# Modulated trunk of a gated convolution layer and a bidirectional state-space layer

A Trainium2 kernel in Tile, and a series of changes to it. Each change is traced through the code, then its result is given.

The kernel keeps the eight feature tiles `x` in SBUF and forms every large product from weights and activations split into a high and a low part, accumulated by TensorE in PSUM. The first layer runs `ada_block`, `modulate` and a gated 31-tap convolution over 16 channel tiles, a layer norm and an output projection onto `x`. The second layer handles four head groups with generators: `phase_a` makes the convolved inputs, `phase_z` the gates, `phase_b` the forward and backward states and outputs, and `out2` the projection. `drive` and `rest` fix the order in which these generators are written into the program. Each tag has a fixed number of slots, and the framework derives all waits from the tiles that instructions read and write.

## The inputs

The reference program's inputs, by name, type and shape:

~~~text
x_prompt: float32 [1, 128, 1024]
x_sample: float32 [1, 512, 1024]
state_fwd: float32 [1, 1, 32, 64, 128]
state_bwd: float32 [1, 1, 32, 64, 128]
c: float32 [1, 1024]
c_ctx: float32 [1024]
ada_w: float32 [2, 1024, 3072]
ada_b: float32 [2, 3072]
norm_g: float32 [2, 1024]
conv_w_in: float32 [1, 1024, 6144]
conv_b_in: float32 [1, 6144]
conv_w_dw: float32 [1, 31, 2048]
conv_b_dw: float32 [1, 2048]
conv_ln_g: float32 [1, 2048]
conv_ln_b: float32 [1, 2048]
conv_w_out: float32 [1, 2048, 1024]
ssd_w_in: float32 [1, 1024, 5184]
ssd_w_conv: float32 [1, 5, 3072]
ssd_b_conv: float32 [1, 3072]
ssd_dt_bias_f: float32 [1, 32]
ssd_dt_bias_b: float32 [1, 32]
ssd_a_log_f: float32 [1, 32]
ssd_a_log_b: float32 [1, 32]
ssd_d: float32 [1, 32]
ssd_norm_g: float32 [1, 2048]
ssd_w_out: float32 [1, 2048, 1024]
final_norm_g: float32 [1024]
~~~

## The kernel

This version passes the check below.

~~~python
from contextlib import ExitStack
import concourse.bass as bass
import concourse.tile as tile
from concourse import mybir
from concourse._compat import with_exitstack
F32 = mybir.dt.float32
F32R = mybir.dt.float32r
I32 = mybir.dt.int32
AF = mybir.ActivationFunctionType
ALU = mybir.AluOpType
P = 128
NT = 640
NP = 128
HN = 320
KD = 8
EPS = 1e-6
CK = 31
NH = 32
NG = 4
PW = 642
_C = {}
_n = 0
for _name, _w in (
    ("ng0", 8), ("ng1", 8), ("fg", 8), ("b_in", 48), ("w_dw", 16 * CK), ("b_dw", 16),
    ("ln_g", 16), ("ln_b", 16), ("ada_b", 48), ("cond", 16), ("w_c", 24 * 5), ("b_c", 24),
    ("sn_g", 16), ("dtb", 1), ("alog", 1), ("sel", 2), ("eye", 128), ("d", 32),
):
    _C[_name] = (_n, _n + _w)
    _n += _w
NCST = _n
@with_exitstack
def trunk(ctx: ExitStack, tc: tile.TileContext, a: dict):
    nc = tc.nc
    PSUM = bass.MemoryType.PSUM
    gp = ctx.enter_context(tc.tile_pool(name="gp", bufs=1))
    dr = ctx.enter_context(tc.tile_pool(name="dr", bufs=1, space=bass.MemoryType.DRAM))
    V, S, G, T = nc.vector, nc.scalar, nc.gpsimd, nc.tensor
    cst = gp.tile([P, NCST], F32, name="cst")
    nc.sync.dma_start(out=cst, in_=a["cst"])
    def c(name, i=0, n=1):
        o = _C[name][0] + i
        return cst[:, o : o + n]
    eye = c("eye", 0, 128)
    ones = gp.tile([P, P], F32, name="ones")
    V.memset(ones, 1.0)
    epsb = gp.tile([P, 1], F32, name="epsb")
    V.memset(epsb, EPS)
    x = []
    for k in range(KD):
        t = gp.tile([P, NT], F32, name=f"x{k}")
        nc.sync.dma_start(out=t, in_=a["x"][:, k, :])
        x.append(t)
    def split_w(src, n, sub, pool=gp, bufs=(2, 3, 3)):
        wf = pool.tile([P, 1024], F32, tag="wf", bufs=bufs[0], name="wf")
        nc.sync.dma_start(out=wf[:, :n], in_=src)
        wh = pool.tile([P, 1024], F32R, tag="wh", bufs=bufs[1], name="wh")
        S.copy(out=wh[:, :n], in_=wf[:, :n])
        wl = pool.tile([P, 1024], F32R, tag="wl", bufs=bufs[2], name="wl")
        sub.tensor_sub(out=wl[:, :n], in0=wf[:, :n], in1=wh[:, :n].bitcast(F32))
        return wh, wl
    sc32 = gp.tile([P, KD, 2], F32, name="sc32")
    S.activation(out=sc32, in_=c("cond", 0, 16).rearrange("p (k c) -> p k c", c=2), func=AF.Silu)
    scr = gp.tile([P, KD, 4], F32R, name="scr")
    S.copy(out=scr[:, :, 0:2], in_=sc32)
    V.tensor_sub(out=scr[:, :, 2:4], in0=sc32, in1=scr[:, :, 0:2].bitcast(F32))
    mod = [gp.tile([P, 24, 2], F32, name=f"mod{l}") for l in range(2)]
    def ada_block(l, q, ptile, sub, **kw):
        ps = ptile("ada_ps")
        for kh in range(2):
            wh, wl = split_w(a["w_ada"][l, q, kh], 1024, sub, **kw)
            for k4 in range(4):
                k = kh * 4 + k4
                T.matmul(ps[0:4, 0:256], lhsT=scr[:, k, :], rhs=wh[:, k4 * 256 : k4 * 256 + 256], start=k == 0, stop=False)
                T.matmul(ps[0:4, 0:256], lhsT=scr[:, k, :], rhs=wl[:, k4 * 256 : k4 * 256 + 256], start=False, stop=k == 7)
        row = gp.tile([4, 256], F32, tag="ada_row", bufs=1, name="ada_row")
        V.tensor_copy(out=row, in_=ps[0:4, 0:256])
        ps2 = ptile("ada_ps2")
        for j in range(2):
            T.matmul(ps2[:, 2 * j : 2 * j + 2], lhsT=row[:, j * 128 : j * 128 + 128], rhs=c("sel", 0, 2)[0:4, :], start=True, stop=True)
        for j in range(2):
            V.tensor_scalar(out=mod[l][:, 2 * q + j, :], in0=ps2[:, 2 * j : 2 * j + 2], scalar1=c("ada_b", 24 * l + 2 * q + j), scalar2=None, op0=ALU.add)
    gsc = [gp.tile([P, KD, 2], F32, name=f"gsc{l}") for l in range(2)]
    def ada_scale(l, k):
        V.tensor_scalar(out=gsc[l][:, k, :], in0=mod[l][:, 8 + k, :], scalar1=1.0, scalar2=c(f"ng{l}", k), op0=ALU.add, op1=ALU.mult)
    def dense(ps, wh, wl, wcol, hi, lo, k, first, last):
        ws, wls = wh[:, wcol : wcol + 128], wl[:, wcol : wcol + 128]
        for n, (w, h) in enumerate(((ws, hi), (ws, lo), (wls, hi))):
            for b in range(2):
                T.matmul(ps[:, b, 0:HN], lhsT=w, rhs=h[:, b * HN : b * HN + HN], start=first and n == 0, stop=last and n == 2)
    EVEN = ((0, HN, 0), (HN, NT, 0))
    ODD = ((0, 384, 0), (384, NT, 128))
    def dense_all(ps, wh, wl, tiles, wofs, banks=EVEN):
        nk = len(tiles)
        for b, (t0, t1, at) in enumerate(banks):
            for k, (hi, lo) in enumerate(tiles):
                ws, wls = wh[:, wofs[k] : wofs[k] + 128], wl[:, wofs[k] : wofs[k] + 128]
                for n, (w, t) in enumerate(((ws, hi), (ws, lo), (wls, hi))):
                    T.matmul(ps[:, b, at : at + t1 - t0], lhsT=w, rhs=t[:, t0:t1], start=k == 0 and n == 0, stop=k == nk - 1 and n == 2)
    SEGS = ((0, slice(0, 64)), (1, slice(64, HN)))
    def halves(t):
        return t.rearrange("p (b n) -> p b n", b=2)
    def gated_residual(l, m, ps):
        for cd, sl in SEGS:
            xv = halves(x[m])[:, :, sl]
            V.scalar_tensor_tensor(out=xv, in0=ps[:, :, sl], scalar=mod[l][:, 16 + m, cd : cd + 1], in1=xv, op0=ALU.mult, op1=ALU.add)
    def rms_rstd(tiles, ptile, ttile):
        acc = ttile("rms_acc")
        S.activation(out=acc, in_=tiles[0], func=AF.Square)
        for k in range(1, KD):
            sq = ttile("rms_sq")
            S.activation(out=sq, in_=tiles[k], func=AF.Square)
            V.tensor_add(out=acc, in0=acc, in1=sq)
        rs = ttile("rms_rs")
        for b in range(2):
            ps = ptile("rms_ps")
            T.matmul(ps[:, 0:HN], lhsT=ones, rhs=acc[:, b * HN : b * HN + HN], start=True, stop=True)
            S.activation(out=rs[:, b * HN : b * HN + HN], in_=ps[:, 0:HN], func=AF.Sqrt, scale=1.0 / 1024, bias=epsb)
            V.reciprocal(out=rs[:, b * HN : b * HN + HN], in_=rs[:, b * HN : b * HN + HN])
        return rs
    def hbuf(name, dt=F32R):
        return gp.tile([P, NT], dt, tag="hT", bufs=16, name=name)
    def modulate(l, k, rs, ttile):
        t = ttile("modt")
        V.tensor_mul(out=t, in0=x[k], in1=rs)
        o = ttile("modo") if l else t
        for cd, sl in SEGS:
            tv = halves(t)[:, :, sl]
            ov = tv if l == 0 else halves(o[:, 0:NP] if cd == 0 else o[:, NP:NT])
            V.tensor_scalar(out=ov, in0=tv, scalar1=gsc[l][:, k, cd : cd + 1], scalar2=mod[l][:, k, cd : cd + 1], op0=ALU.mult, op1=ALU.add)
        hi, lo = hbuf("h_hi"), hbuf("h_lo")
        S.copy(out=hi, in_=o)
        V.tensor_sub(out=lo, in0=o, in1=hi.bitcast(F32))
        return hi, lo
    first = {}
    h = []
    pa_ctx = ExitStack()
    pp = pa_ctx.enter_context(tc.tile_pool(name="l0ps", bufs=1, space=PSUM))
    def pada(name):
        return pp.tile([P, 2, 512], F32, tag="mm", bufs=2, name=name)[:, 0, :]
    def mm(name):
        return pp.tile([P, 2, 512], F32, tag="mm", bufs=2, name=name)
    with tc.tile_pool(name="sp", bufs=1) as sp, tc.tile_pool(name="sps", bufs=1, space=PSUM) as sps:
        def pst(name):
            return sps.tile([P, 512], F32, tag="ada", bufs=4, name=name)
        def stt(name):
            return sp.tile([P, NT], F32, tag="st", bufs=6, name=name)
        rs0 = rms_rstd(x, pst, stt)
        first = [(g, mm(f"u{g}_")) for g in (16, 0)]
        wfirst = []
        for q in range(4):
            kw = dict(pool=sp, bufs=(4, 3, 3))
            ada_block(0, 4 + q, pst, V, **kw)
            ada_block(0, q, pst, V, **kw)
            if q == 0:
                wfirst = [split_w(a["w_in1"][g], 1024, G) for g, _ in first]
            for k in (2 * q, 2 * q + 1):
                ada_scale(0, k)
                h.append(modulate(0, k, rs0, stt))
                for (g, ps), (wh, wl) in zip(first, wfirst):
                    dense(ps, wh, wl, k * 128, *h[k], k, k == 0, k == 7)
    cvp = pa_ctx.enter_context(tc.tile_pool(name="cvps", bufs=1, space=PSUM))
    with tc.tile_pool(name="l0", bufs=1) as lp:
        def cs(name, dt=F32):
            return lp.tile([P, NT], dt, tag="cs", bufs=32, name=name)
        s1 = lp.tile([P, NT], F32, name="s1")
        s2 = lp.tile([P, NT], F32, name="s2")
        def in_tile(mt):
            ps = mm(f"u{mt}_")
            wh, wl = split_w(a["w_in1"][mt], 1024, G)
            dense_all(ps, wh, wl, h, [k * 128 for k in range(KD)])
            return ps
        cv = [None] * 16
        eb = []
        for i in range(4):
            t = lp.tile([P, 2, 30], F32, name=f"eb{i}")
            G.memset(t, 0.0)
            eb.append(t)
        def gate(i, psg, psa):
            sg = lp.tile([P, NT], F32, tag="tm", bufs=2, name="sg")
            S.activation(out=halves(sg), in_=psg[:, :, 0:HN], func=AF.Sigmoid, bias=c("b_in", 16 + i))
            v = lp.tile([P, NT], F32, tag="v", bufs=4, name="v")
            V.scalar_tensor_tensor(out=halves(v), in0=psa[:, :, 0:HN], scalar=c("b_in", i), in1=halves(sg), op0=ALU.add, op1=ALU.mult)
            return i, v
        def w_dw(i, tap):
            return c("w_dw", i * CK + tap)
        def rows(t):
            return t.rearrange("p (r w) -> p r w", w=64)
        def conv(items, npool):
            order = sorted((t for t in range(CK) if t != 15), key=lambda t: -abs(t - 15))
            late, taps = order[:npool], order[npool:]
            accs = [cvp.tile([P, 1024], F32, tag="cva", bufs=2, name="cva")[:, 0:NT] for _ in items]
            for (i, v), acc in zip(items, accs):
                S.activation(out=acc, in_=v, func=AF.Identity, scale=w_dw(i, 15), bias=c("b_dw", i))
            for tap in taps:
                d = tap - 15
                lo, hi = max(0, -d), min(64, 64 - d)
                for (i, v), acc in zip(items, accs):
                    V.scalar_tensor_tensor(out=rows(acc)[:, :, lo:hi], in0=rows(v)[:, :, lo + d : hi + d], scalar=w_dw(i, tap), in1=rows(acc)[:, :, lo:hi], op0=ALU.mult, op1=ALU.add)
            for (i, v), acc in zip(items, accs):
                out = cv[i]
                e = eb[i % 4]
                S.copy(out=e[:, 0, 14:29], in_=v[:, HN : HN + 15])
                S.copy(out=e[:, 1, 0:15], in_=v[:, 49:64])
                ea = e[:, :, :]
                win = bass.AP(tensor=ea.tensor, offset=ea.offset, ap=[list(ea.ap[0]), [30, 2], [1, 15], [1, 15]])
                wa = w_dw(i, 16)
                wv = bass.AP(tensor=wa.tensor, offset=wa.offset, ap=[list(wa.ap[0]), [-16, 2], [1, 15], [0, 15]])
                pr = lp.tile([P, 2, 15, 15], F32, tag="pr", bufs=1, name="seam")
                G.tensor_tensor(out=pr, in0=win, in1=wv, op=ALU.mult)
                for a0, a1, n in ((0, 8, 7), (0, 4, 4), (0, 2, 2), (0, 1, 1)):
                    G.tensor_add(out=pr[:, :, a0 : a0 + n, :], in0=pr[:, :, a0 : a0 + n, :], in1=pr[:, :, a1 : a1 + n, :])
                tps = []
                for tap in late:
                    d = tap - 15
                    lo, hi = max(0, -d), min(64, 64 - d)
                    tp = lp.tile([P, 10, 51], F32, tag="tp", bufs=3, name="tp")
                    S.activation(out=tp[:, :, 0 : hi - lo], in_=rows(v)[:, :, lo + d : hi + d], func=AF.Copy, scale=w_dw(i, tap))
                    tps.append((tp, lo, hi))
                S.copy(out=out, in_=acc)
                for tp, lo, hi in tps:
                    G.tensor_add(out=rows(out)[:, :, lo:hi], in0=rows(out)[:, :, lo:hi], in1=tp[:, :, 0 : hi - lo])
                oa = out[:, 49:64]
                seam = bass.AP(tensor=oa.tensor, offset=oa.offset, ap=[list(oa.ap[0]), [HN - 49, 2], [1, 15]])
                G.tensor_add(out=seam, in0=seam, in1=pr[:, :, 0, :])
        def ln_sums(i):
            out = cv[i]
            if i == 0:
                G.tensor_copy(out=s1, in_=out)
                S.activation(out=s2, in_=out, func=AF.Square)
            else:
                G.tensor_add(out=s1, in0=s1, in1=out)
                sq = lp.tile([P, NT], F32, tag="tm", bufs=2, name="sq")
                S.activation(out=sq, in_=out, func=AF.Square)
                G.tensor_add(out=s2, in0=s2, in1=sq)
        sz = [None] * 16
        def gated(i):
            if i == 0:
                psg, psa = first[0][1], first[1][1]
            else:
                psg, psa = in_tile(16 + i), in_tile(i)
            return gate(i, psg, psa)
        items = [gated(0), gated(1)]
        for i in range(16):
            if i < 14:
                items.append(gated(i + 2))
            cv[i] = cs(f"cv{i}")
            conv([items[i]], 4 if i < 14 else 0)
            if i % 2:
                for j in (i - 1, i):
                    ps = in_tile(32 + j)
                    sz[j] = cs(f"sz{j}")
                    S.activation(out=halves(sz[j]), in_=ps[:, :, 0:HN], func=AF.Silu, bias=c("b_in", 32 + j))
            ln_sums(i)
            if i % 4 == 3:
                ada_block(0, 8 + i // 4, pada, G)
        for q in range(8):
            ada_block(1, q, pada, V)
        for k in range(KD):
            ada_scale(1, k)
        mu = lp.tile([P, NT], F32, tag="tm", bufs=2, name="mu")
        rl = lp.tile([P, NT], F32, tag="tm", bufs=2, name="rl")
        for b in range(2):
            sl = slice(b * HN, b * HN + HN)
            p1 = pada("p1")
            T.matmul(p1[:, 0:HN], lhsT=ones, rhs=s1[:, sl], start=True, stop=True)
            p2 = pada("p2")
            T.matmul(p2[:, 0:HN], lhsT=ones, rhs=s2[:, sl], start=True, stop=True)
            S.mul(out=mu[:, sl], in_=p1[:, 0:HN], mul=1.0 / 2048)
            V.tensor_mul(out=rl[:, sl], in0=mu[:, sl], in1=mu[:, sl])
            V.scalar_tensor_tensor(out=rl[:, sl], in0=p2[:, 0:HN], scalar=1.0 / 2048, in1=rl[:, sl], op0=ALU.mult, op1=ALU.subtract)
            V.tensor_scalar(out=rl[:, sl], in0=rl[:, sl], scalar1=0.0, scalar2=None, op0=ALU.max)
            S.activation(out=rl[:, sl], in_=rl[:, sl], func=AF.Sqrt, bias=epsb)
            V.reciprocal(out=rl[:, sl], in_=rl[:, sl])
        yh, yl = [], []
        for i in range(16):
            t = cv[i]
            V.tensor_sub(out=t, in0=t, in1=mu)
            V.tensor_mul(out=t, in0=t, in1=rl)
            S.activation(out=t, in_=t, func=AF.Silu, scale=c("ln_g", i), bias=c("ln_b", i))
            G.tensor_mul(out=sz[i], in0=sz[i], in1=t)
            hi = hbuf("y_hi")
            S.copy(out=hi, in_=sz[i])
            lo = cs("y_lo", F32R)
            V.tensor_sub(out=lo, in0=sz[i], in1=hi.bitcast(F32))
            yh.append(hi)
            yl.append(lo)
        pa_ctx.close()
        po1 = pa_ctx.enter_context(tc.tile_pool(name="o1ps", bufs=1, space=PSUM))
        def mm(name):
            return po1.tile([P, 2, 512], F32, tag="mm", bufs=4, name=name)
        for pi, (m0, nm) in enumerate(((0, 3), (3, 3), (6, 2))):
            pss = [mm(f"o{m0 + j}_") for j in range(nm)]
            for kp in range(8):
                wh, wl = split_w(a[f"w_out1_{pi}"][kp], 2 * nm * 128, G)
                for k2 in range(2):
                    k = 2 * kp + k2
                    for j in range(nm):
                        dense(pss[j], wh, wl, (k2 * nm + j) * 128, yh[k], yl[k], k, k == 0, k == 15)
            for j in range(nm):
                m = m0 + j
                gated_residual(0, m, pss[j])
    pa_ctx.close()
    with tc.tile_pool(name="l1", bufs=1) as lp, tc.tile_pool(name="l1ps", bufs=1, space=PSUM) as pp:
        def pm(name):
            return pp.tile([P, 512], F32, tag="b", bufs=3, name=name)
        def mm(name):
            return pp.tile([P, 2, 512], F32, tag="mm", bufs=2, name=name)
        def t2k(name):
            return lp.tile([P, 656], F32, tag="t2k", bufs=3, name=name)
        def tnt(name):
            return t2k(name)[:, 0:NT]
        rs1 = rms_rstd(x, pm, tnt)
        h = [modulate(1, k, rs1, tnt) for k in range(KD)]
        if "dbg_x1" in a:
            for k in range(KD):
                nc.sync.dma_start(out=a["dbg_x1"][:, k, :], in_=x[k])
        def in_tile(name, src):
            ps = mm(name)
            wh, wl = split_w(src, 1024, V)
            dense_all(ps, wh, wl, h, [k * 128 for k in range(KD)], ODD)
            return ps
        for q in range(8, 12):
            ada_block(1, q, pm, V)
        msk = lp.tile([P, P], I32, name="msk")
        nc.sync.dma_start(out=msk, in_=a["msk"])
        R = slice(0, 64)
        cols1 = [lp.tile([P, P], F32, name=f"cols1_{ch}") for ch in range(5)]
        cols2 = [lp.tile([P, P], F32, name=f"cols2_{ch}") for ch in range(5)]
        decb = lp.tile([P, 64, 5], F32, name="decb")
        acd = dr.tile([64, NT], F32, name="acd")
        decd = dr.tile([64, 5], F32, name="decd")
        if True:
            pdt = in_tile("dt", a["w_dt"])
            def tr(name):
                if name in ("xr", "rp", "e", "q"):
                    return lp.tile([P, NT], F32, tag="yhl", bufs=4, name=name)
                return lp.tile([P, NT], F32, tag="gf", bufs=5, name=name)
            xr, rp, e, q, t, u = (tr(n) for n in ("xr", "rp", "e", "q", "t", "u"))
            xr, rp, e, q, t, u = (z[R, :] for z in (xr, rp, e, q, t, u))
            S.activation(out=xr[:, 0:NP], in_=pdt[R, 0, 0:NP], func=AF.Identity, bias=c("dtb")[R, :])
            S.activation(out=halves(xr[:, NP:NT]), in_=pdt[R, :, 128:384], func=AF.Identity, bias=c("dtb")[R, :])
            V.tensor_scalar(out=rp, in0=xr, scalar1=0.0, scalar2=None, op0=ALU.max)
            V.scalar_tensor_tensor(out=e, in0=xr, scalar=-1.0, in1=xr, op0=ALU.mult, op1=ALU.min)
            S.activation(out=e, in_=e, func=AF.Exp)
            V.tensor_scalar(out=q, in0=e, scalar1=2.0, scalar2=None, op0=ALU.add)
            V.reciprocal(out=q, in_=q)
            V.tensor_mul(out=t, in0=e, in1=q)
            V.tensor_mul(out=t, in0=t, in1=t)
            V.tensor_scalar(out=u, in0=t, scalar1=1.0 / 17, scalar2=None, op0=ALU.mult)
            for n in (15, 13, 11, 9, 7, 5, 3):
                V.scalar_tensor_tensor(out=u, in0=u, scalar=1.0 / n, in1=t, op0=ALU.add, op1=ALU.mult)
            V.tensor_scalar(out=u, in0=u, scalar1=1.0, scalar2=2.0, op0=ALU.add, op1=ALU.mult)
            V.tensor_mul(out=q, in0=q, in1=u)
            V.tensor_mul(out=e, in0=e, in1=q)
            V.tensor_add(out=e, in0=e, in1=rp)
            S.activation(out=u, in_=rp, func=AF.Exp, scale=-1.0)
            V.tensor_mul(out=u, in0=u, in1=q)
            V.tensor_add(out=u, in0=u, in1=rp)
            S.activation(out=u, in_=u, func=AF.Ln)
            V.scalar_tensor_tensor(out=u, in0=xr, scalar=0.0, in1=u, op0=ALU.min, op1=ALU.add)
            an = lp.tile([P, 1], F32, name="an")
            S.activation(out=an[R, :], in_=c("alog")[R, :], func=AF.Exp)
            V.tensor_scalar(out=q, in0=e, scalar1=an[R, :], scalar2=-1.0, op0=ALU.mult, op1=ALU.mult)
            V.memset(t, 1.0)
            t5 = t.rearrange("p (c l) -> p c l", l=128)
            V.memset(t5[0:32, :, 0:1], 0.0)
            V.memset(t5[32:64, :, 127:128], 0.0)
            ac = rp
            V.tensor_tensor_scan(out=ac[0:32, :], data0=t[0:32, :], data1=q[0:32, :], initial=0.0, op0=ALU.mult, op1=ALU.add)
            V.tensor_tensor_scan(out=ac[32:64, ::-1], data0=t[32:64, ::-1], data1=q[32:64, ::-1], initial=0.0, op0=ALU.mult, op1=ALU.add)
            nc.sync.dma_start(out=acd, in_=ac)
            stk1 = tr("stk1")
            stk2 = tr("stk2")
            V.tensor_sub(out=stk1[0:64, :], in0=ac, in1=u)
            ea = xr
            S.activation(out=ea, in_=ac, func=AF.Exp)
            V.tensor_copy(out=stk1[64:128, :], in_=ea)
            a5 = ac.rearrange("p (c l) -> p c l", l=128)
            w5 = t.rearrange("p (c l) -> p c l", l=128)
            V.tensor_sub(out=w5[0:32], in0=a5[0:32, :, 127:128].broadcast_to([32, 5, 128]), in1=a5[0:32])
            V.tensor_sub(out=w5[32:64], in0=a5[32:64, :, 0:1].broadcast_to([32, 5, 128]), in1=a5[32:64])
            S.activation(out=t, in_=t, func=AF.Exp)
            V.tensor_mul(out=stk2[0:64, :], in0=t, in1=e)
            V.tensor_copy(out=stk2[64:128, :], in_=e)
            e5 = ea.rearrange("p (c l) -> p c l", l=128)
            de = lp.tile([P, 5], F32, name="de")
            V.tensor_copy(out=de[0:32, :], in_=e5[0:32, :, 127])
            V.tensor_copy(out=de[32:64, :], in_=e5[32:64, :, 0])
            nc.sync.dma_start(out=decd, in_=de[0:64, :])
            nc.sync.dma_start(out=decb, in_=decd.unsqueeze(0).broadcast_to([P, 64, 5]))
            for ch in range(5):
                for stk, cols in ((stk1, cols1), (stk2, cols2)):
                    pt = pp.tile([P, 512], F32, tag="tr", bufs=1, name="pt")
                    T.transpose(pt[:, 0:128], stk[:, ch * 128 : ch * 128 + 128], eye)
                    S.copy(out=cols[ch], in_=pt[:, 0:128])
        up = []
        for i in range(2):
            t = lp.tile([P, 646], F32, name=f"up{i}")
            G.memset(t[:, 0:2], 0.0)
            G.memset(t[:, 130:132], 0.0)
            G.memset(t[:, 644:646], 0.0)
            up.append(t)
        nup = [0]
        def xbc(name, j, tag, bufs):
            ps = in_tile(name, a["w_xbc"][j])
            u = up[nup[0] % 2]
            nup[0] += 1
            S.copy(out=u[:, 2:130], in_=ps[:, 0, 0:NP])
            S.copy(out=halves(u[:, 132:644]), in_=ps[:, :, 128:384])
            acc = t2k("cacc")[:, 0:PW]
            S.activation(out=acc, in_=u[:, 0:PW], func=AF.Identity, scale=c("w_c", j * 5), bias=c("b_c", j))
            for d in range(1, 5):
                V.scalar_tensor_tensor(out=acc, in0=u[:, d : d + PW], scalar=c("w_c", j * 5 + d), in1=acc, op0=ALU.mult, op1=ALU.add)
            o = lp.tile([P, PW], F32, tag=tag, bufs=bufs, name=name)
            S.activation(out=o, in_=acc, func=AF.Silu)
            return o
        def cofs(ch):
            return 0 if ch == 0 else 2 + ch * 128
        D8 = lambda ap: ap.rearrange("p (h q) -> p h q", h=8)
        def bc64(cols, o):
            return cols[:, o : o + 8].unsqueeze(2).broadcast_to([P, 8, 64])
        grp = {}
        def phase_a(g):
            xt = [lp.tile([P, 512], F32, tag="xt", bufs=10, name=f"xt{g}_{ch}") for ch in range(5)]
            for j in range(4):
                xs = xbc("xs", 4 * g + j, "xs", 1)
                pt = pp.tile([P, 512], F32, tag="tr", bufs=1, name="ptx")
                for ch in range(4):
                    T.transpose(pt[:, ch * 128 : ch * 128 + 128], xs[:, cofs(ch) : cofs(ch) + 128], eye)
                for ch in range(4):
                    S.copy(out=xt[ch][:, j * 128 : j * 128 + 128], in_=pt[:, ch * 128 : ch * 128 + 128])
                pt = pp.tile([P, 512], F32, tag="tr", bufs=1, name="ptx4")
                T.transpose(pt[:, 0:128], xs[:, cofs(4) : cofs(4) + 128], eye)
                S.copy(out=xt[4][:, j * 128 : j * 128 + 128], in_=pt[:, 0:128])
                yield
            B = xbc("B", 16 + g, "bc", 2)
            Bt = lp.tile([P, 5, 128], F32, tag="Bt", bufs=1, name="Bt")
            for c0, c1 in ((0, 4), (4, 5)):
                pt = pp.tile([P, 512], F32, tag="tr", bufs=1, name="ptb")
                for ch in range(c0, c1):
                    T.transpose(pt[:, (ch - c0) * 128 : (ch - c0) * 128 + 128], B[:, cofs(ch) : cofs(ch) + 128], eye)
                S.copy(out=Bt[:, c0:c1, :], in_=pt[:, 0 : (c1 - c0) * 128].rearrange("p (c n) -> p c n", n=128))
            yield
            C = xbc("C", 20 + g, "bc", 2)
            grp[g] = (xt, B, Bt, C, None)
            yield
        def chunk_cols(t, ch):
            if ch == 0:
                return halves(t)[:, :, 0:64]
            o = HN * ((ch - 1) // 2) + 64 + 128 * ((ch - 1) % 2)
            return t[:, o : o + 128]
        last_tr = {}
        def phase_z(g):
            hold = ExitStack()
            xt, B, Bt, C, _ = grp[g]
            zs = [lp.tile([P, 512], F32, tag="zs", bufs=5, name=f"zs{g}_{ch}") for ch in range(5)]
            for hf in range(2):
                ws = [split_w(a["w_z"][2 * g + hf, kh], 1024, V) for kh in range(2)]
                for ch in range(5):
                    ps = pm("pz")
                    if g and ch == 0 and hf == 0:
                        hold.enter_context(tc.issue_after(last_tr[g - 1].ins))
                    for k in range(KD):
                        wh, wl = ws[k // 4]
                        o = (k % 4) * 256
                        for n, (st, mv) in enumerate(((h[k][0], wh), (h[k][0], wl), (h[k][1], wh))):
                            T.matmul(ps[:, 0:256], lhsT=st[:, ch * 128 : ch * 128 + 128], rhs=mv[:, o : o + 256], start=k == 0 and n == 0, stop=k == 7 and n == 2)
                    hold.close()
                    S.activation(out=zs[ch][:, hf * 256 : hf * 256 + 256], in_=ps[:, 0:256], func=AF.Silu)
                    if ch % 2:
                        yield
                yield
            grp[g] = (xt, B, Bt, C, zs)
        def phase_b(g):
            xt, B, Bt, C, _ = grp[g]
            o8 = 8 * g
            sf, sb = {}, {}
            for st, key, c0 in ((sf, "st_f", 1), (sb, "st_b", 4)):
                st[c0] = lp.tile([P, 512], F32, tag="st", bufs=7, name=f"{key}{c0}")
                nc.sync.dma_start(out=st[c0], in_=a[key][g])
            def chunk_state(ch, back):
                xw = lp.tile([P, 512], F32, tag="xw", bufs=2, name="xw")
                G.tensor_mul(out=D8(xw), in0=D8(xt[ch]), in1=bc64(cols2[ch], 32 * back + o8))
                ps = pp.tile([P, 512], F32, tag="b", bufs=3, name="pst")
                T.matmul(ps, lhsT=Bt[:, ch, :], rhs=xw, start=True, stop=True)
                return ps
            def chain(step, back):
                st = sb if back else sf
                ch = 4 - step if back else 1 + step
                nx = ch - 1 if back else ch + 1
                ps = chunk_state(ch, back)
                st[nx] = lp.tile([P, 512], F32, tag="st", bufs=7, name="stn")
                dec = decb[:, 32 * back + o8 : 32 * back + o8 + 8, ch].unsqueeze(2).broadcast_to([P, 8, 64])
                G.tensor_mul(out=D8(st[nx]), in0=D8(st[ch]), in1=dec)
                V.tensor_add(out=st[nx], in0=st[nx], in1=ps)
            def final_prompt(back):
                ps = chunk_state(0, back)
                o = lp.tile([P, 512], F32, tag="st", bufs=7, name="stp")
                S.copy(out=o, in_=ps)
                nc.sync.dma_start(out=a["o_st"][back, g], in_=o)
            ssq = lp.tile([P, 5], F32, tag="ssq", bufs=2, name="ssq")
            def chunk_y(ch):
                l0 = cofs(ch)
                gfs = []
                for hq in range(2):
                    gf = lp.tile([P, 4, 128], F32, tag="gf", bufs=5, name="gf")
                    gb = lp.tile([P, 4, 128], F32, tag="gf", bufs=5, name="gb")
                    for gt, o in ((gf, o8 + 4 * hq), (gb, 32 + o8 + 4 * hq)):
                        nc.sync.dma_start(out=gt, in_=acd[o : o + 4, ch * 128 : ch * 128 + 128].unsqueeze(0).broadcast_to([P, 4, 128]))
                        G.tensor_sub(out=gt, in0=gt, in1=cols1[ch][:, o : o + 4].unsqueeze(2).broadcast_to([P, 4, 128]))
                    V.copy_predicated(out=gf, mask=msk.unsqueeze(1).broadcast_to([P, 4, 128]), data=gb)
                    S.activation(out=gf, in_=gf, func=AF.Exp)
                    gfs.append(gf)
                pcb = pp.tile([P, 512], F32, tag="b", bufs=3, name="pcb")
                T.matmul(pcb[:, 0:128], lhsT=B[:, l0 : l0 + 128], rhs=C[:, l0 : l0 + 128], start=True, stop=True)
                for gf in gfs:
                    V.tensor_mul(out=gf, in0=gf, in1=pcb[:, 0:128].unsqueeze(1).broadcast_to([P, 4, 128]))
                cbd = lp.tile([P, 1], F32, tag="cbd", bufs=2, name="cbd")
                junk = lp.tile([P, 128], F32, tag="junk", bufs=1, name="junk")
                V.scalar_tensor_tensor(out=junk, in0=pcb[:, 0:128], scalar=1.0, in1=eye, op0=ALU.mult, op1=ALU.mult, accum_out=cbd)
                co = lp.tile([P, 8], F32, tag="co", bufs=2, name="co")
                V.scalar_tensor_tensor(out=co, in0=cols2[ch][:, 96 + o8 : 104 + o8], scalar=cbd, in1=c("d", o8, 8), op0=ALU.mult, op1=ALU.add)
                y = lp.tile([P, 512], F32, tag="y", bufs=2, name="y")
                G.tensor_mul(out=D8(y), in0=D8(xt[ch]), in1=co.unsqueeze(2).broadcast_to([P, 8, 64]))
                py = pp.tile([P, 512], F32, tag="b", bufs=3, name="py")
                for hh in range(8):
                    T.matmul(py[:, hh * 64 : hh * 64 + 64], lhsT=gfs[hh // 4][:, hh % 4, :], rhs=xt[ch][:, hh * 64 : hh * 64 + 64], start=True, stop=True)
                V.tensor_add(out=y, in0=y, in1=py)
                if ch:
                    for st, o in ((sf, 64 + o8), (sb, 96 + o8)):
                        po = pp.tile([P, 512], F32, tag="b", bufs=3, name="po")
                        T.matmul(po, lhsT=C[:, l0 : l0 + 128], rhs=st[ch], start=True, stop=True)
                        yo = lp.tile([P, 512], F32, tag="yo", bufs=2, name="yo")
                        V.tensor_mul(out=D8(yo), in0=D8(po), in1=bc64(cols1[ch], o))
                        G.tensor_add(out=y, in0=y, in1=yo)
                zs = grp[g][4]
                V.tensor_mul(out=zs[ch], in0=zs[ch], in1=y)
                sq = lp.tile([P, 512], F32, tag="yo", bufs=2, name="ysq")
                S.activation(out=sq, in_=zs[ch], func=AF.Square, accum_out=ssq[:, ch : ch + 1])
            for s in range(3):
                chain(s, 0)
                yield
            for back in range(2):
                final_prompt(back)
            yield
            for s, ch in enumerate((4, 3, 2, 1, 0)):
                if s < 3:
                    chain(s, 1)
                chunk_y(ch)
                yield
            zs = grp[g][4]
            S.activation(out=ssq, in_=ssq, func=AF.Sqrt, scale=1.0 / 512, bias=epsb)
            V.reciprocal(out=ssq, in_=ssq)
            for ch in range(5):
                S.activation(out=zs[ch], in_=zs[ch], func=AF.Copy, scale=ssq[:, ch : ch + 1])
            yh, yl = [], []
            for j in range(4):
                gj = c("sn_g", 4 * g + j)
                if g < 3:
                    hi = lp.tile([P, NT], F32R, tag="yhl", bufs=4, name="yh")
                    lo = lp.tile([P, NT], F32R, tag="yhl", bufs=4, name="yl")
                else:
                    hi, lo = hbuf("yh"), hbuf("yl")
                for c0, c1 in ((0, 4), (4, 5)):
                    pt = pp.tile([P, 512], F32, tag="tr", bufs=1, name="pty")
                    n = (c1 - c0) * 128
                    for ch in range(c0, c1):
                        last_tr[g] = T.transpose(pt[:, (ch - c0) * 128 : (ch - c0) * 128 + 128], zs[ch][:, j * 128 : j * 128 + 128], eye)
                    for ch in range(c0, c1):
                        pv = pt[:, (ch - c0) * 128 : (ch - c0) * 128 + 128]
                        ho, lw = chunk_cols(hi, ch), chunk_cols(lo, ch)
                        if ch == 0:
                            pv = halves(pv)
                        S.activation(out=ho, in_=pv, func=AF.Copy, scale=gj)
                        V.scalar_tensor_tensor(out=lw, in0=pv, scalar=gj, in1=ho.bitcast(F32), op0=ALU.mult, op1=ALU.subtract)
                yh.append(hi)
                yl.append(lo)
                yield
            grp[g] = (yh, yl)
        def out2(g):
            yh, yl = grp[g]
            for hf in range(2):
                tiles = [(yh[2 * hf + k], yl[2 * hf + k]) for k in range(2)]
                for mq in range(2):
                    wh, wl = split_w(a["w_out2"][g, hf, mq], 1024, V)
                    for j in range(4):
                        m = 4 * mq + j
                        ps = mm("o2")
                        dense_all(ps, wh, wl, tiles, [k * 512 + j * 128 for k in range(2)])
                        gated_residual(1, m, ps)
                        if j % 2:
                            yield
        def drive(main, other, most=99):
            for _ in main:
                if most:
                    next(other, None)
                    most -= 1
        def rest(*gens):
            for g in gens:
                for _ in g:
                    pass
        bs = [phase_b(g) for g in range(NG)]
        rest(phase_a(0))
        for g in range(NG):
            drive(phase_z(g), bs[g], 4)
            if g < 3:
                drive(phase_a(g + 1), bs[g])
                rest(bs[g], out2(g))
            else:
                rest(bs[g], out2(g))
        rs2 = rms_rstd(x, pm, tnt)
        for k in range(KD):
            o = t2k("fo")[:, 0:NT]
            V.scalar_tensor_tensor(out=o, in0=x[k], scalar=c("fg", k), in1=rs2, op0=ALU.mult, op1=ALU.mult)
            nc.sync.dma_start(out=a["o_y"][:, k, :], in_=o)
def layout(inp):
    import numpy as np
    f = {k: np.asarray(v) for k, v in inp.items()}
    con = np.ascontiguousarray
    z = {}
    xa = np.concatenate([f["x_prompt"].reshape(2, 64, 1024), f["x_sample"].reshape(2, 256, 1024)], axis=1)
    z["x"] = con(xa.reshape(NT, KD, P).transpose(2, 1, 0))
    z["w_ada"] = con(f["ada_w"].reshape(2, 2, 4, P, 12, 256).transpose(0, 4, 1, 3, 2, 5)).reshape(2, 12, 2, P, 1024)
    z["w_in1"] = con(f["conv_w_in"][0].reshape(KD, P, 48, 128).transpose(2, 1, 0, 3)).reshape(48, P, 1024)
    wo = f["conv_w_out"][0].reshape(8, 2, P, 1024)
    for i, (m0, nm) in enumerate(((0, 3), (3, 3), (6, 2))):
        z[f"w_out1_{i}"] = con(wo[:, :, :, m0 * 128 : (m0 + nm) * 128].transpose(0, 2, 1, 3)).reshape(8, P, 2 * nm * 128)
    wi = f["ssd_w_in"][0]
    z["w_xbc"] = con(wi[:, 2048:5120].reshape(KD, P, 24, 128).transpose(2, 1, 0, 3)).reshape(24, P, 1024)
    z["w_z"] = con(wi[:, 0:2048].reshape(2, 4, P, 8, 256).transpose(3, 0, 2, 1, 4)).reshape(8, 2, P, 1024)
    wd = np.zeros((KD, P, 128), np.float32)
    wd[:, :, 0:64] = wi[:, 5120:5184].reshape(KD, P, 64)
    z["w_dt"] = con(wd.transpose(1, 0, 2)).reshape(P, 1024)
    z["w_out2"] = con(f["ssd_w_out"][0].reshape(4, 2, 2, P, 2, 512).transpose(0, 1, 4, 3, 2, 5)).reshape(4, 2, 2, P, 1024)
    for k, n in (("st_f", "state_fwd"), ("st_b", "state_bwd")):
        z[k] = con(f[n][0, 0].reshape(NG, 8, 64, 128).transpose(0, 3, 1, 2)).reshape(NG, P, 512)
    cs = np.zeros((P, NCST), np.float32)
    def put(name, arr):
        lo, hi = _C[name]
        cs[: arr.shape[0], lo:hi] = arr
    def cols(v):
        return v.reshape(-1, P).T
    put("ng0", cols(f["norm_g"][0]))
    put("ng1", cols(f["norm_g"][1]))
    put("fg", cols(f["final_norm_g"]))
    put("b_in", cols(f["conv_b_in"][0]))
    put("w_dw", f["conv_w_dw"][0].reshape(CK, 16, P).transpose(2, 1, 0).reshape(P, 16 * CK))
    put("b_dw", cols(f["conv_b_dw"][0]))
    put("ln_g", cols(f["conv_ln_g"][0]))
    put("ln_b", cols(f["conv_ln_b"][0]))
    put("ada_b", f["ada_b"].reshape(48, P).T)
    put("cond", np.stack([f["c_ctx"].reshape(KD, P).T, f["c"][0].reshape(KD, P).T], axis=-1).reshape(P, 16))
    put("w_c", f["ssd_w_conv"][0].reshape(5, 24, P).transpose(2, 1, 0).reshape(P, 120))
    put("b_c", cols(f["ssd_b_conv"][0]))
    put("sn_g", cols(f["ssd_norm_g"][0]))
    put("dtb", np.concatenate([f["ssd_dt_bias_f"][0], f["ssd_dt_bias_b"][0]])[:, None])
    put("alog", np.concatenate([f["ssd_a_log_f"][0], f["ssd_a_log_b"][0]])[:, None])
    sel = np.zeros((4, 2), np.float32)
    sel[0, 0] = sel[1, 1] = sel[2, 0] = sel[3, 1] = 1.0
    put("sel", sel)
    put("eye", np.eye(P, dtype=np.float32))
    put("d", np.broadcast_to(f["ssd_d"][0][None, :], (P, NH)))
    z["cst"] = cs
    z["msk"] = np.tril(np.ones((P, P), np.int32), -1)
    return z
OUTS = {"o_y": (P, KD, NT), "o_st": (2, NG, P, 512)}
def unlayout(o_y, o_st):
    import numpy as np
    y = np.ascontiguousarray(o_y.transpose(2, 1, 0)).reshape(2, HN, 1024)
    st = np.ascontiguousarray(o_st.reshape(2, NG, P, 8, 64).transpose(0, 1, 3, 4, 2)).reshape(2, 1, 1, NH, 64, 128)
    return (
        np.ascontiguousarray(y[:, :64]).reshape(1, NP, 1024),
        np.ascontiguousarray(y[:, 64:]).reshape(1, NT - NP, 1024),
        st[0],
        st[1],
    )
def kernel(**inputs):
    import concourse.bacc as bacc
    from concourse.bass_utils import run_bass_kernel_spmd
    nc = bacc.Bacc("TRN2", target_bir_lowering=False, num_devices=1)
    arrays = layout(inputs)
    aps = {}
    for n, v in arrays.items():
        aps[n] = nc.dram_tensor(n, v.shape, mybir.dt.from_np(v.dtype), kind="ExternalInput").ap()
    for n, s in OUTS.items():
        aps[n] = nc.dram_tensor(n, s, F32, kind="ExternalOutput").ap()
    with tile.TileContext(nc) as tc:
        trunk(tc, aps)
    r = run_bass_kernel_spmd(nc, [arrays], core_ids=[0])
    return unlayout(*(r.results[0][n] for n in OUTS))
~~~

## The check

Each version is built for the chip and then run in the instruction-level simulator with its race detector on. The run must end, and the outputs must be finite and agree with the reference within bounds. A version can fail by a data race (a PSUM bank conflict among them), a semaphore race, a deadlock, NaN or inf, wrong values, a read of memory that it has not written, or a refusal by the build. The simulator fills memory that was never written with NaN and refuses most reads of bytes that still belong to an earlier tile. Tile gives a tile its slot at its first write; tiles of one tag take their slots in the order in which the code first writes them, while other ready work may be reordered; a deadlock over slots is found when the kernel is built.

## Change 1, to the kernel above

~~~diff
--- before.py
+++ after.py
@@ -188,7 +188,7 @@
         def conv(items, npool):
             order = sorted((t for t in range(CK) if t != 15), key=lambda t: -abs(t - 15))
             late, taps = order[:npool], order[npool:]
-            accs = [cvp.tile([P, 1024], F32, tag="cva", bufs=2, name="cva")[:, 0:NT] for _ in items]
+            accs = [pp.tile([P, 1024], F32, tag="cva", bufs=2, name="cva")[:, 0:NT] for _ in items]
             for (i, v), acc in zip(items, accs):
                 S.activation(out=acc, in_=v, func=AF.Identity, scale=w_dw(i, 15), bias=c("b_dw", i))
             for tap in taps:
~~~

The change allocates the `conv` accumulators, tag `cva`, from the pool `pp` (`l0ps`) instead of `cvp`, which stays open without tiles. Two things are to be checked: whether the `mm` and `cva` slots of `l0ps` fit the eight PSUM banks beside the `ada` slots of `sps` while both pools are open, and whether each `cva` slot is released by `S.copy(out=out, in_=acc)` before its reuse.

`mm` allocates `[P, 2, 512]` in F32, which is 4 KiB per partition or two banks, with `bufs=2`: four banks of `l0ps`. The changed line puts into the same pool a `[P, 1024]` tile, again two banks, with `bufs=2`: four more. `sps` declares `tag="ada", bufs=4` with `[P, 512]` tiles of one bank: four banks.

The Trainium skill, page "PSUM — Partial Sum Buffer", gives eight banks of 2 KiB per partition. `l0ps` is entered on `pa_ctx` before `sps` and closed only after it, and its space covers all its tags for that whole time. It takes 4 + 4 = 8 banks, so `sps` needs four where none is left: 12 banks against 8. The empty `cvps` returns nothing.

Each `conv` call receives one item and uses one `cva` slot. ScalarE starts `acc`, VectorE adds the taps, and `S.copy(out=out, in_=acc)` is the last reader, so the slot is free after that copy. Reuse is sound, but `sps` cannot be placed.

Verdict: the build refuses it.

Result: the version was refused by the build.

~~~text
ValueError: Not enough space for pool "sps" with 8 kb per partition, max_allocated=0 in MemoryType.PSUM. There was 0 banks left
  Pool allocated at kernel.py:142
  line 688, in kernel: trunk(tc, aps)
~~~

## Change 2, to the kernel above

~~~diff
--- before.py
+++ after.py
@@ -149,8 +149,8 @@
         wfirst = []
         for q in range(4):
             kw = dict(pool=sp, bufs=(4, 3, 3))
-            ada_block(0, 4 + q, pst, V, **kw)
-            ada_block(0, q, pst, V, **kw)
+            ada_block(0, 4 + q, pada, V, **kw)
+            ada_block(0, q, pada, V, **kw)
             if q == 0:
                 wfirst = [split_w(a["w_in1"][g], 1024, G) for g, _ in first]
             for k in (2 * q, 2 * q + 1):
~~~

The change makes the `ada_block` calls of the first `q` loop take their PSUM tiles from `pada`, tag `mm`, instead of `pst`, tag `ada`. Two things are to be checked: whether the partial sums in `u16_` and `u0_` stay intact from `k == 0` to `k == 7`, and whether every `ada_ps` and `ada_ps2` can obtain one of the two `mm` slots while those sums are open.

`dense` writes `ps[:, b, 0:HN]`, so `u16_` and `u0_` each use both banks of their own slot, one accumulation group per bank. Of the 8 × 3 matmuls of a group only the first has `start=first and n == 0` true. Each tile keeps its slot until `gate` reads it, so no other tile writes those banks, and the partial sums stay intact.

The four `mm` tiles of `q == 0` come first: `ada_ps` and `ada_ps2`, twice. They are drained into `row` and `mod`, and their slots return. Then `k == 0` first writes `u16_` and `u0_`, which take both slots.

At `q == 1` the next `ada_ps` needs a slot and finds two of two held. They return only when `gate` has read sums finished at `k == 7`. `k == 2` already needs `h[2]`, and `modulate` for it reads `gsc[0]` and `mod[0]` columns that come from blocks 5 and 1. Those are the blocks of `q == 1`. The `ada_ps` waits for the sums, and the sums wait for that `ada_ps`: a closed circle.

Verdict: it deadlocks.

Result: the version deadlocked.

~~~text
DeadlockException: Deadlock detected!
Tile wh_313 (needed by I-314, InstTensorCopy from kernel.py::57) is waiting for a slot of tag 'wh' (without tag= or offset=, a tile's tag is its name) of pool 'sp' (bufs=3); all of that tag's slots are held by wh_263, wh_277, wh_299.
Tile ada_ps_260 (needed by I-267, InstMatmult from kernel.py::73) is waiting for a slot of tag 'mm' of pool 'l0ps' (bufs=2); all of that tag's slots are held by u0__133, u16__132.
Tile wh_682 (needed by I-683, InstTensorCopy from kernel.py::57) is waiting for a slot of tag 'wh' (without tag= or offset=, a tile's tag is its name) of pool 'gp' (bufs=3); all of that tag's slots are held by wh_208, wh_214, wh_627.
[cut]
~~~

## Change 3, to the kernel above

~~~diff
--- before.py
+++ after.py
@@ -136,21 +136,19 @@
     pa_ctx = ExitStack()
     pp = pa_ctx.enter_context(tc.tile_pool(name="l0ps", bufs=1, space=PSUM))
     def pada(name):
-        return pp.tile([P, 2, 512], F32, tag="mm", bufs=2, name=name)[:, 0, :]
+        return pp.tile([P, 512], F32, tag="ada", bufs=1, name=name)
     def mm(name):
         return pp.tile([P, 2, 512], F32, tag="mm", bufs=2, name=name)
-    with tc.tile_pool(name="sp", bufs=1) as sp, tc.tile_pool(name="sps", bufs=1, space=PSUM) as sps:
-        def pst(name):
-            return sps.tile([P, 512], F32, tag="ada", bufs=4, name=name)
+    with tc.tile_pool(name="sp", bufs=1) as sp:
         def stt(name):
             return sp.tile([P, NT], F32, tag="st", bufs=6, name=name)
-        rs0 = rms_rstd(x, pst, stt)
+        rs0 = rms_rstd(x, pada, stt)
         first = [(g, mm(f"u{g}_")) for g in (16, 0)]
         wfirst = []
         for q in range(4):
             kw = dict(pool=sp, bufs=(4, 3, 3))
-            ada_block(0, 4 + q, pst, V, **kw)
-            ada_block(0, q, pst, V, **kw)
+            ada_block(0, 4 + q, pada, V, **kw)
+            ada_block(0, q, pada, V, **kw)
             if q == 0:
                 wfirst = [split_w(a["w_in1"][g], 1024, G) for g, _ in first]
             for k in (2 * q, 2 * q + 1):
@@ -158,7 +156,6 @@
                 h.append(modulate(0, k, rs0, stt))
                 for (g, ps), (wh, wl) in zip(first, wfirst):
                     dense(ps, wh, wl, k * 128, *h[k], k, k == 0, k == 7)
-    cvp = pa_ctx.enter_context(tc.tile_pool(name="cvps", bufs=1, space=PSUM))
     with tc.tile_pool(name="l0", bufs=1) as lp:
         def cs(name, dt=F32):
             return lp.tile([P, NT], dt, tag="cs", bufs=32, name=name)
@@ -188,7 +185,8 @@
         def conv(items, npool):
             order = sorted((t for t in range(CK) if t != 15), key=lambda t: -abs(t - 15))
             late, taps = order[:npool], order[npool:]
-            accs = [cvp.tile([P, 1024], F32, tag="cva", bufs=2, name="cva")[:, 0:NT] for _ in items]
+            accp = pp.tile([P, 1536], F32, tag="cva", bufs=1, name="cva")
+            accs = [accp[:, n * NT : n * NT + NT] for n in range(len(items))]
             for (i, v), acc in zip(items, accs):
                 S.activation(out=acc, in_=v, func=AF.Identity, scale=w_dw(i, 15), bias=c("b_dw", i))
             for tap in taps:
@@ -240,19 +238,20 @@
                 psg, psa = in_tile(16 + i), in_tile(i)
             return gate(i, psg, psa)
         items = [gated(0), gated(1)]
-        for i in range(16):
-            if i < 14:
-                items.append(gated(i + 2))
-            cv[i] = cs(f"cv{i}")
-            conv([items[i]], 4 if i < 14 else 0)
-            if i % 2:
-                for j in (i - 1, i):
-                    ps = in_tile(32 + j)
-                    sz[j] = cs(f"sz{j}")
-                    S.activation(out=halves(sz[j]), in_=ps[:, :, 0:HN], func=AF.Silu, bias=c("b_in", 32 + j))
-            ln_sums(i)
-            if i % 4 == 3:
-                ada_block(0, 8 + i // 4, pada, G)
+        for p in range(8):
+            nxt = [gated(2 * p + 2), gated(2 * p + 3)] if p < 7 else []
+            for i in (2 * p, 2 * p + 1):
+                cv[i] = cs(f"cv{i}")
+            conv(items, 4 if p < 7 else 0)
+            for i in (2 * p, 2 * p + 1):
+                ps = in_tile(32 + i)
+                sz[i] = cs(f"sz{i}")
+                S.activation(out=halves(sz[i]), in_=ps[:, :, 0:HN], func=AF.Silu, bias=c("b_in", 32 + i))
+            for i in (2 * p, 2 * p + 1):
+                ln_sums(i)
+            if p % 2:
+                ada_block(0, 8 + p // 2, pada, G)
+            items = nxt
         for q in range(8):
             ada_block(1, q, pada, V)
         for k in range(KD):
@@ -449,23 +448,18 @@
                 return halves(t)[:, :, 0:64]
             o = HN * ((ch - 1) // 2) + 64 + 128 * ((ch - 1) % 2)
             return t[:, o : o + 128]
-        last_tr = {}
         def phase_z(g):
-            hold = ExitStack()
             xt, B, Bt, C, _ = grp[g]
             zs = [lp.tile([P, 512], F32, tag="zs", bufs=5, name=f"zs{g}_{ch}") for ch in range(5)]
             for hf in range(2):
                 ws = [split_w(a["w_z"][2 * g + hf, kh], 1024, V) for kh in range(2)]
                 for ch in range(5):
                     ps = pm("pz")
-                    if g and ch == 0 and hf == 0:
-                        hold.enter_context(tc.issue_after(last_tr[g - 1].ins))
                     for k in range(KD):
                         wh, wl = ws[k // 4]
                         o = (k % 4) * 256
                         for n, (st, mv) in enumerate(((h[k][0], wh), (h[k][0], wl), (h[k][1], wh))):
                             T.matmul(ps[:, 0:256], lhsT=st[:, ch * 128 : ch * 128 + 128], rhs=mv[:, o : o + 256], start=k == 0 and n == 0, stop=k == 7 and n == 2)
-                    hold.close()
                     S.activation(out=zs[ch][:, hf * 256 : hf * 256 + 256], in_=ps[:, 0:256], func=AF.Silu)
                     if ch % 2:
                         yield
@@ -539,6 +533,7 @@
                 S.activation(out=sq, in_=zs[ch], func=AF.Square, accum_out=ssq[:, ch : ch + 1])
             for s in range(3):
                 chain(s, 0)
+                chain(s, 1)
                 yield
             for back in range(2):
                 final_prompt(back)
@@ -565,7 +560,7 @@
                     pt = pp.tile([P, 512], F32, tag="tr", bufs=1, name="pty")
                     n = (c1 - c0) * 128
                     for ch in range(c0, c1):
-                        last_tr[g] = T.transpose(pt[:, (ch - c0) * 128 : (ch - c0) * 128 + 128], zs[ch][:, j * 128 : j * 128 + 128], eye)
+                        T.transpose(pt[:, (ch - c0) * 128 : (ch - c0) * 128 + 128], zs[ch][:, j * 128 : j * 128 + 128], eye)
                     for ch in range(c0, c1):
                         pv = pt[:, (ch - c0) * 128 : (ch - c0) * 128 + 128]
                         ho, lw = chunk_cols(hi, ch), chunk_cols(lo, ch)
~~~

The change gives `pada` one `ada` bank, runs `conv` on pairs in a shared `cva` tile, drops `issue_after`, and adds `chain(s, 1)` to the first loop of `phase_b`. Two things are to be checked: whether seven `st` slots cover all states live at once, and whether the `pz` matmuls and the `pty` transposes can always proceed over the `zs` slots without the ordering edge.

In each group the `st` tiles are first written as `st_f1`, `st_b4`, `sf[2]`, `sb[3]`, `sf[3]`, `sb[2]`, `sf[4]`, `sb[1]`, two `stp`, then `sb[3]`, `sb[2]`, `sb[1]` again, because the `chunk_y` loop still calls `chain(s, 1)` and rebinds `st[nx]` to equal values. No `chunk_y` reads the first three `sb` copies. The first `sb[3]` ends with the multiply that fills `sb[2]` and yields its slot to the eighth tile. The first `sb[2]` and `sb[1]` yield theirs to the `stp` tiles. Those return after their DMAs and serve the new `sb[3]` and `sb[2]`; the last `sb[1]` takes a slot left by `chunk_y(4)`. Seven suffice.

The `pty` transposes need the single `tr` slot and `yhl` slots, which `out2` returns. `pz` needs a `b` slot, granted after the previous group's last `py`. An early `pz` holds a `b` slot and keeps `wh` and `wl` slots that are granted after all those of `out2`; its Silu waits for a `zs` slot that the transposes free, and they wait on nothing it holds.

In `l0ps`, `mm`, `ada` and `cva` take 4 + 1 + 3 = 8 banks. The one `ada` slot and the one `cva` slot are drained by readers that need no later tile of their tag.

Verdict: it passes the check.

Result: the version passed the check.

## Change 4, on top of change 3

~~~diff
--- before.py
+++ after.py
@@ -448,7 +448,9 @@
                 return halves(t)[:, :, 0:64]
             o = HN * ((ch - 1) // 2) + 64 + 128 * ((ch - 1) % 2)
             return t[:, o : o + 128]
+        last_tr = {}
         def phase_z(g):
+            hold = ExitStack()
             xt, B, Bt, C, _ = grp[g]
             zs = [lp.tile([P, 512], F32, tag="zs", bufs=5, name=f"zs{g}_{ch}") for ch in range(5)]
             for hf in range(2):
@@ -538,9 +540,7 @@
             for back in range(2):
                 final_prompt(back)
             yield
-            for s, ch in enumerate((4, 3, 2, 1, 0)):
-                if s < 3:
-                    chain(s, 1)
+            for ch in range(5):
                 chunk_y(ch)
                 yield
             zs = grp[g][4]
~~~

The change removes `chain(s, 1)` from the `chunk_y` loop, runs `chunk_y` in ascending order, and adds an unused `last_tr` and `hold`. Two things are to be checked: whether the three `b` slots held for `chain` and `final_prompt` are released without waiting on a later `chunk_y`, and whether the states in `sf` and `sb` and both `stp` tiles can obtain the seven `st` slots in first-write order.

`chunk_state` fills a `pst` in tag `b`. In `chain` its last reader is `V.tensor_add(out=st[nx], in0=st[nx], in1=ps)`, and in `final_prompt` it is `S.copy(out=o, in_=ps)`. Both write an `st` tile, so these `b` slots return only as `st` slots are granted.

In group 0 the `st` tiles are first written as `st_f1`, `st_b4`, `sf[2]`, `sb[3]`, `sf[3]`, `sb[2]`, `sf[4]`, `sb[1]` and two `stp`. `chunk_y(ch)` reads `sf[ch]` and `sb[ch]` for `ch` 1 to 4, so all eight states must live until then. The first seven hold seven of seven slots. `sb[1]` gets none, and its `pst` keeps one `b` slot. Both `stp` stand behind it in the tag, and their `pst` tiles keep the other two.

An `st` slot returns only after a `po` matmul in some `chunk_y`. That needs `b`, as do the rest of `pz` and every `pcb`; `chunk_y(0)`, which reads no state, needs `pcb` too. Three of three `b` slots wait for `st`, and `st` waits for `b`.

Verdict: it deadlocks.

Result: the version deadlocked.

~~~text
DeadlockException: Deadlock detected!
Tile gb_7173 (needed by I-7176, InstDMACopy from kernel.py::505) is waiting for a slot of tag 'gf' of pool 'l1' (bufs=5); all of that tag's slots are held by gf_6928, gf_6936, gf_7045, gf_7053, gf_7172.
Tile stn_6687 (needed by I-6688, InstTensorTensor from kernel.py::490) is waiting for a slot of tag 'st' of pool 'l1' (bufs=7); all of that tag's slots are held by st_b4_6567, st_f1_6565, stn_6574, stn_6581, stn_6640, stn_6647, stn_6680.
Tile pz_6768 (needed by I-6769, InstMatmult from kernel.py::464) is waiting for a slot of tag 'b' of pool 'l1ps' (bufs=3); all of that tag's slots are held by pst_6685, pst_6756, pst_6763.
[cut]
~~~

## Change 5, on top of change 3

~~~diff
--- before.py
+++ after.py
@@ -448,18 +448,23 @@
                 return halves(t)[:, :, 0:64]
             o = HN * ((ch - 1) // 2) + 64 + 128 * ((ch - 1) % 2)
             return t[:, o : o + 128]
+        last_tr = {}
         def phase_z(g):
+            hold = ExitStack()
             xt, B, Bt, C, _ = grp[g]
             zs = [lp.tile([P, 512], F32, tag="zs", bufs=5, name=f"zs{g}_{ch}") for ch in range(5)]
             for hf in range(2):
                 ws = [split_w(a["w_z"][2 * g + hf, kh], 1024, V) for kh in range(2)]
                 for ch in range(5):
                     ps = pm("pz")
+                    if g and ch == 0 and hf == 0:
+                        hold.enter_context(tc.issue_after(last_tr[g - 1].ins))
                     for k in range(KD):
                         wh, wl = ws[k // 4]
                         o = (k % 4) * 256
                         for n, (st, mv) in enumerate(((h[k][0], wh), (h[k][0], wl), (h[k][1], wh))):
                             T.matmul(ps[:, 0:256], lhsT=st[:, ch * 128 : ch * 128 + 128], rhs=mv[:, o : o + 256], start=k == 0 and n == 0, stop=k == 7 and n == 2)
+                    hold.close()
                     S.activation(out=zs[ch][:, hf * 256 : hf * 256 + 256], in_=ps[:, 0:256], func=AF.Silu)
                     if ch % 2:
                         yield
@@ -533,7 +538,6 @@
                 S.activation(out=sq, in_=zs[ch], func=AF.Square, accum_out=ssq[:, ch : ch + 1])
             for s in range(3):
                 chain(s, 0)
-                chain(s, 1)
                 yield
             for back in range(2):
                 final_prompt(back)
@@ -560,7 +564,7 @@
                     pt = pp.tile([P, 512], F32, tag="tr", bufs=1, name="pty")
                     n = (c1 - c0) * 128
                     for ch in range(c0, c1):
-                        T.transpose(pt[:, (ch - c0) * 128 : (ch - c0) * 128 + 128], zs[ch][:, j * 128 : j * 128 + 128], eye)
+                        last_tr[g] = T.transpose(pt[:, (ch - c0) * 128 : (ch - c0) * 128 + 128], zs[ch][:, j * 128 : j * 128 + 128], eye)
                     for ch in range(c0, c1):
                         pv = pt[:, (ch - c0) * 128 : (ch - c0) * 128 + 128]
                         ho, lw = chunk_cols(hi, ch), chunk_cols(lo, ch)
~~~

The change removes `chain(s, 1)` from the first loop of `phase_b` and restores `last_tr`, `hold` and the `issue_after` edge in `phase_z`. Two things are to be checked: whether `last_tr[g - 1]` names the last `pty` transpose of the previous group when `phase_z(g)` reads it, and whether each `sb[ch]` is written before `chunk_y(ch)` reads it, within seven `st` slots.

`last_tr[g]` is rebound at every `T.transpose` into `pty`: `j` runs 0 to 3, and within each `j` chunks 0 to 3 come before chunk 4. It ends at `j` 3, chunk 4. `rest(bs[g], out2(g))` exhausts that generator before the loop reaches the next `phase_z`, and `if g and ch == 0 and hf == 0` skips group 0, so the key exists and names the last transpose. The edge puts the 24 matmuls of one `pz` behind it. That transpose needs `zs`, the `tr` slot and `yhl` slots returned by `out2(g - 1)`, none of which waits for this `pz`.

`chain(s, 1)` stands ahead of `chunk_y(ch)`. Step 0 writes `sb[3]` and reads the loaded `sb[4]`; step 1 writes `sb[2]` before `chunk_y(3)`; step 2 writes `sb[1]`, read by `chunk_y(1)`. The tiles `st_f1`, `st_b4`, `sf[2]`, `sf[3]`, `sf[4]` and two `stp` fill seven slots. `sb[3]` and `sb[2]` take the `stp` slots after the DMAs to `o_st`, and `sb[1]` takes one that `chunk_y(4)` leaves. Every state is ready, within seven slots.

Verdict: it passes the check.

Result: the version passed the check.

## Change 6, on top of change 5

~~~diff
--- before.py
+++ after.py
@@ -211,7 +211,7 @@
                 for tap in late:
                     d = tap - 15
                     lo, hi = max(0, -d), min(64, 64 - d)
-                    tp = lp.tile([P, 10, 51], F32, tag="tp", bufs=3, name="tp")
+                    tp = lp.tile([P, 10, 51], F32, tag="tp", bufs=4, name="tp")
                     S.activation(out=tp[:, :, 0 : hi - lo], in_=rows(v)[:, :, lo + d : hi + d], func=AF.Copy, scale=w_dw(i, tap))
                     tps.append((tp, lo, hi))
                 S.copy(out=out, in_=acc)
~~~

The change raises the `bufs` of the tag `tp` in `conv` from three to four. Two things are to be checked: whether the pool `l0`, with the added `tp` slot, fits in SBUF beside the tiles of `gp`, and whether each `tp` slot is reused only after the `G.tensor_add` that reads its previous tile.

`gp` stays open throughout `trunk`. Per partition it holds `cst` with 1,004 columns (4,016 bytes), `ones` and `epsb` (516), eight `x` tiles (20,480), 2 + 3 + 3 weight slots of 4,096 (32,768), sixteen `hT` slots of 2,560 (40,960), `ada_row` (1,024) and `sc32`, `scr`, `mod`, `gsc` (704): 100,468 bytes.

`l0` holds 32 `cs` slots (81,920), `s1` and `s2` (5,120), two `tm` (5,120), four `v` (10,240), four `eb` (960), `pr` (1,800) and now four `tp` of 10 × 51 × 4 = 2,040 (8,160): 113,320 bytes. The Trainium skill, page "SBUF — State Buffer", leaves about 208 KiB per partition after the descriptor scratch, about 212,800 bytes. The two pools need 213,788 before any padding, about 1,000 too many.

Each `tp` is written by one ScalarE activation and read by one `G.tensor_add`. An item has at most four, so four slots hold them all, and a later `tp` is granted only after that add. Reuse is sound, yet `l0` finds no room.

Verdict: the build refuses it.

Result: the version was refused by the build.

~~~text
ValueError: Not enough space for pool "l0" with 110.78125 kb per partition, max_allocated=0 in MemoryType.SB. There was 109.6875 kb per partition left
  Pool allocated at kernel.py:159
  line 687, in kernel: trunk(tc, aps)
~~~

## Change 7, on top of change 5

~~~diff
--- before.py
+++ after.py
@@ -457,8 +457,6 @@
                 ws = [split_w(a["w_z"][2 * g + hf, kh], 1024, V) for kh in range(2)]
                 for ch in range(5):
                     ps = pm("pz")
-                    if g and ch == 0 and hf == 0:
-                        hold.enter_context(tc.issue_after(last_tr[g - 1].ins))
                     for k in range(KD):
                         wh, wl = ws[k // 4]
                         o = (k % 4) * 256
~~~

The change removes the `issue_after` edge from `phase_z`, leaving `hold` empty and `last_tr` recorded but unread. Two things are to be checked: whether `pz` matmuls issued ahead of the previous group's `pty` transposes leave those transposes able to run and free the `zs` slots, and whether the `wh`, `wl` and `b` slots can be granted in first-write order across `out2(g - 1)` and `phase_z(g)`.

The `pty` transposes of group g - 1 read `zs`, fill the one `tr` slot and drain into `yhl` tiles, whose four slots return once `out2(g - 1)` has finished `hf` 0. A `pz` matmul reads `h`, `wh` and `wl` and occupies a `b` slot; only the Silu after it needs a `zs` slot. The tags are disjoint, so an early `pz` leaves `tr` and `yhl` free. Its Silu waits for the transposes, and they never wait for it.

In tag `b` the last tiles ahead of `pz` are `pcb` and `py` of `chunk_y(0)`, drained by VectorE without any `pz`. `wh` and `wl` have three slots each. `out2(g - 1)` first writes four pairs, then `phase_z(g)` two for `hf` 0. The second of these is granted only when three of the four are released, hence at least one of `hf` 1. Its matmuls read all of `yh[2]` and `yh[3]`, so every `pty` transpose has run before `pz` reaches `k` 4. No grant waits on a later one.

Verdict: it passes the check.

Result: the version passed the check.
